# Multi-layer attention and gated-MLP network with adaptive modulation and split-precision projections

A Trainium2 kernel in Tile, and a series of changes to it. Each change is traced through the code, then its result is given.

The kernel pushes 256 rows of width 2048 through projections whose operands are split into a high and a low F32R part; `mm3` forms a product from three PE matmuls accumulating in PSUM. Weights stream through the `wraw`, `wh` and `wl` slots in the order of `PLAN`, normally one chunk of `CK` = 2 row blocks per step. Most other work is written as callbacks: `after` places a function a number of steps ahead, and `through` sends a transpose or a small matmul through the queue `trq` and its evacuation one step later. Large activations rotate through six `b16` slots and small row tiles through eleven `t2` slots. Tile derives the waits from the order in which these callbacks emit reads and writes, so a read must be emitted after the write it needs.

## The inputs

The reference program's inputs, by name, type and shape:

~~~text
x: float32 [1, 256, 2048]
norm_a: float32 [1, 2048]
w_in_a: float32 [1, 2048, 4096]
w_grp_a: float32 [1, 4, 512, 512]
scale_a: float32 [1, 2048]
w_out_a: float32 [1, 2048, 2048]
norm_kv: float32 [2048]
w_k: float32 [2048, 2048]
w_v: float32 [2048, 2048]
norm_b: float32 [1, 2048]
w_in_b: float32 [1, 2048, 8192]
w_out_b: float32 [1, 2048, 2048]
norm_f: float32 [2048]
c_2: float32 [1, 2048]
ada_w_2: float32 [2, 2048, 6144]
ada_b_2: float32 [2, 6144]
norm_g_2: float32 [2, 2048]
a_w_in_2: float32 [1, 2048, 12288]
a_ln_g_2: float32 [1, 4096]
a_ln_b_2: float32 [1, 4096]
a_w_s_2: float32 [1, 16, 128, 128]
a_b_s_2: float32 [1, 16, 128]
a_w_out_2: float32 [1, 4096, 2048]
kv_ada_w_2: float32 [2048, 4096]
kv_ada_b_2: float32 [4096]
kv_norm_g_2: float32 [2048]
kv_w_dkv_2: float32 [2048, 576]
kv_g_kva_2: float32 [512]
kv_w_ukv_2: float32 [512, 4096]
kv_g_kn_2: float32 [128]
kv_g_kr_2: float32 [64]
b_w_in_2: float32 [1, 2048, 2560]
b_g_qa_2: float32 [1, 512]
b_w_uq_2: float32 [1, 512, 3072]
b_g_qn_2: float32 [1, 128]
b_g_qr_2: float32 [1, 64]
b_w_out_2: float32 [1, 2048, 2048]
~~~

## The kernel

This version passes the check below. Parts that the changes do not touch are left out, as marked.

~~~python
import math
from contextlib import ExitStack
import numpy as np
import concourse.bass as bass
import concourse.tile as tile
from concourse import mybir
from concourse._compat import with_exitstack
F32 = mybir.dt.float32
F32R = mybir.dt.float32r
AF = mybir.ActivationFunctionType
OP = mybir.AluOpType
AX = mybir.AxisListType
PSUM = bass.MemoryType.PSUM
P = 128
D = 2048
S = 256
T = 2
NB = 512
KT = D // P
EPS = 1e-6
WINDOWS = (2, 4, 8, 16)
DILATED = ((128, 1), (512, 4), (2048, 16))
NEG = -1e30
CK = 2
LAG = 2
AHEAD = 4
FETCH = 3
_VEC = [
# ... lines 29 to 38 left out
NVEC = _n
@with_exitstack
def tile_kernel(ctx: ExitStack, tc: tile.TileContext, A: dict, out: bass.AP):
# ... lines 42 to 44 left out
    const = ctx.enter_context(tc.tile_pool(name="const", bufs=1))
    big = ctx.enter_context(tc.tile_pool(name="big", bufs=6))
    wp = ctx.enter_context(tc.tile_pool(name="wp", bufs=5))
    t4 = ctx.enter_context(tc.tile_pool(name="t4", bufs=4))
    t2 = ctx.enter_context(tc.tile_pool(name="t2", bufs=11))
    st = ctx.enter_context(tc.tile_pool(name="st", bufs=20))
    acc_p = ctx.enter_context(tc.tile_pool(name="acc", bufs=4, space=PSUM))
    tr_p = ctx.enter_context(tc.tile_pool(name="tr", bufs=2, space=PSUM))
    scx = ExitStack()
    sc_p = scx.enter_context(tc.tile_pool(name="sc", bufs=1, space=PSUM))
    dram = ctx.enter_context(tc.tile_pool(name="dram", bufs=1, space=bass.MemoryType.DRAM))
    phase = {}
    def open_phase(name, bufs):
# ... lines 58 to 60 left out
        phase["pool"] = phase["stack"].enter_context(tc.tile_pool(name=name, bufs=bufs))
        phase["name"] = name
    def B16(dt, name):
        return big.tile([P, 16, 256], dt, tag="b16", name=name)
    def T2(name, dt=F32):
        return t2.tile([P, NB], dt, tag="t2", name=name)
    def ST(name):
        return st.tile([P, 16], F32, tag="st", name=name)
    def PC(name):
        return const.tile([P, 2048], F32, tag="pc", name=name)
    def acc(name):
        return acc_p.tile([P, NB], F32, tag="acc", name=name)
    def trp(name):
        return tr_p.tile([P, 4, P], F32, tag="tr", name=name)
    uid = [0]
    def nm(s):
        uid[0] += 1
        return f"{s}_{uid[0]}"
    PLAN = []
    def plan(W, n0, K=KT, nn=NB, wk0=0, first=(), k0=0):
        k, i = k0, 0
        while k < K:
            n = first[i] if i < len(first) else min(CK, K - k)
            kk = (wk0 + k) % CK
            PLAN.append((W[n0 // nn, (wk0 + k) // CK, :, kk:kk + n, :], n, nn))
            k += n
            i += 1
    def spans(cuts):
        return list(zip((0, *cuts), (*cuts, KT)))
    def plan_pair(W0, n0, W1, n1, *cuts):
        for ka, kb in spans(cuts):
            plan(W0, n0, kb, k0=ka)
            plan(W1, n1, kb, k0=ka)
# ... lines 94 to 97 left out
    GW = 2 * D
    plan(w_in_a, 0, first=(1, 1))
    NFIRST = len(PLAN)
# ... lines 101 to 130 left out
    plan(b_w_in, NB)
    L3 = ["q0", "k0", "k1", "k2", "q1", "k3", "q2", "z1", "q3", "z2", "z3"]
    for kind, hq in L3:
        hq = int(hq)
        if kind == "z":
            plan(b_w_in, NB + hq * NB)
        for b in range(2 if kind != "z" else 0):
            if kind == "q":
                plan(w_uq, (2 * hq + b) * 384, K=4, nn=384)
            else:
                plan(w_ukv, (2 * hq + b) * NB, K=4)
    plan_pair(w_out2, 0, w_out2, NB, 8, 12)
    plan(w_out2, 2 * NB)
    plan(w_out2, 3 * NB)
    vec = const.tile([P, NVEC], F32, name="vec")
    sp.dma_start(vec, A["vecT"])
    xT = B16(F32, "xT")
    def V(name, a=None, b=None):
        lo, hi = _OFF[name]
        if a is None:
            return vec[:, lo:hi]
        return vec[:, lo + a:lo + b]
    ident = const.tile([P, P], F32, name="ident")
    mhalf = const.tile([P, 16], F32, name="mhalf")
    dve.memset(mhalf, -0.5)
    def rstd(ssq, w, n, name):
        ms = ST(nm(name + "_ms"))
        dve.tensor_scalar(ms[:, :w], ssq, 1.0 / n, EPS, op0=OP.mult, op1=OP.add)
        r = ST(nm(name + "_r"))
        pool.tensor_tensor(r[:, :w], ms[:, :w], mhalf[:, :w], op=OP.pow)
        return r
    clk = {"s": 0, "c": 0, "dma": 0, "hi": 0, "ahead": AHEAD, "rate": 0.0, "due": 0.0, "head": 0, "ada": 0}
    tasks = {}
    raws, parts = {}, {}
    def after(d, fn):
        tasks.setdefault(clk["s"] + d, []).append(fn)
    trq, headq, slow = [], [], []
    ready = set()
    def when(d, keys, fn):
        def go():
            if ready.issuperset(keys):
                fn()
            else:
                after(1, go)
        after(d, go)
    def through(d, name, fill, use):
        def go():
            pt = trp(nm(name))
            fill(pt)
            after(1, lambda: use(pt))
        if d:
            after(d, lambda: trq.append(go))
        else:
            trq.append(go)
    def after_each(d, *fns):
        for i, fn in enumerate(fns):
            after(d + i, fn)
    def fetch(c):
        src, nk, nn = PLAN[c]
        if c < NFIRST:
            xs = xk[c]
            sp.dma_start(xT[:, xs, :], A["xT"][:, xs, :])
        w = wp.tile([P, CK * NB], F32, tag="wraw", name=nm("wraw"), bufs=5)
        v = w[:, :nk * nn].rearrange("p (k n) -> p k n", k=nk)
        sp.dma_start(v, src)
        raws[c] = v
    def high(c):
        _, nk, nn = PLAN[c]
        if c < NFIRST:
            xs = xk[c]
            n = xs.stop - xs.start
            dve.tensor_mul(xT[:, xs, :], xT[:, xs, :], V("norm_a")[:, xs].unsqueeze(2).to_broadcast([P, n, 256]))
            act.activation(hH[:, xs, :], xT[:, xs, :], AF.Copy)
        wh = wp.tile([P, CK * NB], F32R, tag="wh", name=nm("wh"))
        h = wh[:, :nk * nn].rearrange("p (k n) -> p k n", k=nk)
        act.activation(h, raws[c], AF.Copy)
        parts[c] = [h]
    def low(c):
        _, nk, nn = PLAN[c]
        if c < NFIRST:
            xs = xk[c]
            dve.tensor_sub(hL[:, xs, :], xT[:, xs, :], hH[:, xs, :].bitcast(F32))
        wl = wp.tile([P, CK * NB], F32R, tag="wl", name=nm("wl"))
        l = wl[:, :nk * nn].rearrange("p (k n) -> p k n", k=nk)
# ... lines 215 to 241 left out
    def end():
        clk["due"] += clk["rate"]
        while clk["due"] >= 1:
            clk["due"] -= 1
            next(ada_gen, None)
    def take():
        c = clk["c"]
        clk["c"] += 1
        return parts.pop(c)
    def mm3(p, hH, hL, k, t, wh, wl, j, nn, start, stop):
        ts = slice(t * P, (t + 1) * P)
        pe.matmul(p[:, :nn], hH[:, k, ts], wh[:, j, :nn], start=start, stop=False)
        pe.matmul(p[:, :nn], hH[:, k, ts], wl[:, j, :nn], start=False, stop=False)
        pe.matmul(p[:, :nn], hL[:, k, ts], wh[:, j, :nn], start=False, stop=stop)
    class Stream:
        def __init__(self, names, H, L, K, order, nn=NB, lag=0):
            self.H, self.L, self.K, self.order, self.nn, self.lag = H, L, K, order, nn, lag
            self.ws = []
            self.names, self.ps = names, [None] * len(names)
        def __len__(self):
            return len(self.order) + self.lag
# ... lines 263 to 277 left out
    def chunks(K, first=()):
# ... lines 279 to 283 left out
        return o
    def proj(hH, hL, K, name, nn=NB, first=()):
        s = Stream([name], hH, hL, K, chunks(K, first), nn)
        for i in range(len(s)):
            s.step(i)
        return s.ps[0]
    def pair_order(*cuts):
        return [(b, k, CK) for ka, kb in spans(cuts) for b in (0, 1) for k in range(ka, kb, CK)]
    def proj2(names, H, L, cuts, done):
# ... lines 293 to 298 left out
        done(1, s.ps[1])
    def split_to(H, L, src):
        act.activation(H, src, AF.Copy)
        dve.tensor_sub(L, src, H.bitcast(F32))
    def transpose_block(src, name):
        pt = trp(nm(name))
        for j in range(4):
            pe.transpose(pt[:, j, :], src[:, j * P:(j + 1) * P], ident)
        return pt
    def tr_then(d, src, name, fn):
        def fill(pt):
            for j in range(4):
                pe.transpose(pt[:, j, :], src[:, j * P:(j + 1) * P], ident)
        through(d, name, fill, fn)
    def bcast_rows(ap, n):
        return bass.AP(tensor=ap.tensor, offset=ap.offset, ap=[[0, P], [1, n]])
    sc = const.tile([P, D], F32, tag="silu_c", name="silu_c")
    ada = {}
    def ada_init():
        sp.dma_start(sc, bcast_rows(A["c_2"][0], D))
        after(2, lambda: act.activation(sc, sc, AF.Silu))
    adaw = (A["ada_w0"], A["ada_w1"])
    gates = []
    for i in range(2):
        gd = dram.tile([1, D], F32, name=f"gate{i}")
        gates.append(gd)
    shd = [dram.tile([1, D], F32, name=f"shift{i}") for i in range(2)]
    shWd = [dram.tile([1, NB], F32, name=f"shiftW{i}") for i in range(2)]
    def store_row(src, dst, name, n=16):
        def cp(pt):
            row = T2(nm(name))
            dve.tensor_copy(row[:n, :P], pt[:n, 0, :])
            after(1, lambda: sp.dma_start(dst[0].rearrange("(k p) -> k p", p=P), row[:n, :P]))
        through(3, name, lambda pt: pe.transpose(pt[:n, 0, :], src, ident), cp)
    done = set()
    def ada_vec(key, W, n0):
        d = const.tile([P, 16], F32, name="ada_" + key)
        ada[key] = d
        bias = V(key + "_b")
        def part(j, half):
            clk["ada"] += 1
            if phase["name"] == "room" and clk["ada"] % 3:
                w = phase["pool"].tile([P, CK * NB], F32, tag="araw", name=nm("araw"))
            else:
                w = wp.tile([P, CK * NB], F32, tag="wraw", name=nm("araw"), bufs=5)
# ... lines 344 to 359 left out
    def ada_shift(i, W):
        d = ST(f"sh_dot{i}")
        def part(q, jp, row):
            clk["ada"] += 1
            w = wp.tile([P, CK * NB], F32, tag="wraw", name=nm("sraw"), bufs=5).rearrange("p (j n) -> p j n", j=2)
# ... lines 365 to 388 left out
    def need(*keys):
        assert done.issuperset(keys), (keys, done)
# ... lines 391 to 394 left out
    xn = big.tile([P, T, D], F32, tag="b16", name="x_nat")
# ... lines 396 to 400 left out
    def x_load(t):
        sp.dma_start(xn[:, t, :], A["x"][0, t * P:(t + 1) * P, :])
    def x_stat(t, j0):
        for j in (j0, j0 + 1):
            act.activation(T2(nm("junk")), xn[:, t, j * NB:(j + 1) * NB], AF.Square,
                           accum_out=ssq[:, 4 * t + j:4 * t + j + 1])
    def ssq_sum(s, name):
        r = ST(nm(name))
        dve.tensor_reduce(r[:, :T], s[:, :T * 4].rearrange("p (t j) -> p t j", t=T), axis=AX.X, op=OP.add)
        return r
    def x_inv():
        ms = ssq_sum(ssq, "ssqx")
        dve.tensor_scalar(ms[:, :T], ms[:, :T], 1.0 / D, EPS, op0=OP.mult, op1=OP.add)
        pool.tensor_tensor(inv[:, :T], ms[:, :T], mhalf[:, :T], op=OP.pow)
    def consts_0():
        sp.dma_start(ident, A["ident"])
        sp.dma_start(band, A["band"])
# ... lines 418 to 422 left out
    def u_evac(g, ps, d):
        us = []
        pH = t4.tile([P, 4, 256], F32R, tag="t4", name=nm("poolH"))
        pL = t4.tile([P, 4, 256], F32R, tag="t4", name=nm("poolL"))
        pooled[g] = (pH, pL)
        def copy():
            for t in range(T):
                u = T2(nm("u"))
                act.activation(u, ps[t], AF.Copy, scale=inv[:, t:t + 1])
                us.append(u)
        def two(pt):
            return pt.rearrange("p a b -> p (a b)").rearrange("p (c t) -> p c t", c=2)
# ... lines 435 to 449 left out
    def gate_grp(g):
# ... lines 451 to 454 left out
        def silu():
            for t in range(T):
                act.activation(sg[t], ps[t], AF.Silu, scale=inv[:, t:t + 1])
        def scale():
            for t in range(T):
                dve.tensor_mul(sg[t], sg[t], sb)
        after_each(1, silu, scale)
        pg = proj(*pooled.pop(g), 4, f"grp{g}")
        def y():
            for t in range(T):
                dve.tensor_mul(sg[t], pg[t], sg[t])
# ... lines 466 to 476 left out
    def consts_1():
        sp.dma_start(m0, A["mask0"].rearrange("p g k -> p (g k)"))
        sp.dma_start(m1, A["mask1"].rearrange("p g k -> p (g k)"))
        sp.dma_start(rope, A["rope1"])
    after(12, consts_1)
    clk["rate"] = 0.3
    x1d = dram.tile([S, D], F32, name="x1d")
# ... lines 484 to 490 left out
        def load():
            for t in range(T):
                sp.dma_start(xbs[t], A["x"][0, t * P:(t + 1) * P, js])
        after(4, load)
        ps = proj(yH, yL, KT, f"oa{j}")
        def add():
            for t in range(T):
                dve.tensor_add(xbs[t], ps[t], xbs[t])
        def square():
            for t in range(T):
                act.activation(ps[t], xbs[t], AF.Square, accum_out=ssq1[:, 4 * t + j:4 * t + j + 1])
        def store():
            for t in range(T):
                sp.dma_start(x1d[t * P:(t + 1) * P, js], xbs[t])
# ... lines 505 to 512 left out
            def lows():
                for tmp, H, L in zip(tmps, (kvH, bH), (kvL, bL)):
                    dve.tensor_sub(L[:, ks, ts], tmp, H[:, ks, ts].bitcast(F32))
# ... lines 516 to 522 left out
    def inv_b():
        invb.append(rstd(ssq_sum(ssq1, "ssq1")[:, :T], T, D, "inv_b"))
    def rope_inv():
        for t in range(T):
            dve.tensor_scalar(rope[:, t], rope[:, t], invb[0][:, t:t + 1], None, op0=OP.mult)
# ... lines 528 to 544 left out
                def out(pt):
                    act.activation(dst(t), pt, AF.Copy)
                    ready.add((key, t))
# ... lines 548 to 551 left out
    vv = big.tile([P, T, D], F32, tag="b16", name="v1")
# ... lines 553 to 558 left out
        def v_evac(ps=ps, hq=hq):
            for t in range(T):
                act.activation(vv[:, t, hq * NB:(hq + 1) * NB], ps[t], AF.Copy, scale=invb[0][:, t:t + 1])
# ... lines 562 to 572 left out
    def head1(d, hq, hh):
# ... lines 574 to 580 left out
        def score(t):
            nk = P * (t + 1)
            ps[t] = sc_p.tile([P, 1024], F32, tag="sc", name=nm("a1sc"))
# ... lines 584 to 586 left out
        def top(t):
# ... lines 588 to 590 left out
            sm[t] = phase["pool"].tile([P, 768], F32, tag="t3", name=nm("a1sm")) if t else T2(nm("a1sm0"))
# ... lines 592 to 594 left out
        def expo(t):
            n = 3 * P * (t + 1)
            act.activation(sm[t][:, :n], sm[t][:, :n], AF.Exp, scale=scale, bias=s[0][:, 2 + t:3 + t],
                           accum_out=s[0][:, 4 + t:5 + t])
# ... lines 599 to 605 left out
        def etr(pt):
            pe.transpose(pt[:, 0, :], sm[0][:, :P], ident)
            pe.transpose(pt[:, 1, :], sm[1][:, :P], ident)
            pe.transpose(pt[:, 2, :], sm[1][:, P:256], ident)
        def ecopy(pt):
            e = x["e"] = T2(nm("a1eT"))[:, :384].rearrange("p (i d) -> p i d", i=3)
            act.activation(e, pt[:, :3, :], AF.Copy)
            through(1, "a1po", pv, norm)
        def pv(po):
            e = x["e"]
            vs = slice(h * P, (h + 1) * P)
            pe.matmul(po[:, 0, :], e[:, 0, :], vv[:, 0, vs], start=True, stop=True)
            pe.matmul(po[:, 1, :], e[:, 1, :], vv[:, 0, vs], start=True, stop=False)
            pe.matmul(po[:, 1, :], e[:, 2, :], vv[:, 1, vs], start=False, stop=True)
        def norm(po):
            if hq in sgs:
                m = T2(nm("mh"))[:, :2 * P].rearrange("p (t d) -> p t d", t=T)
                for t in range(T):
                    dve.scalar_tensor_tensor(m[:, t, :], po[:, t, :], s[0][:, 6 + t:7 + t], sgs[hq][t][:, hs],
                                             op0=OP.mult, op1=OP.mult)
                def fill(pt):
                    for t in range(T):
                        pe.transpose(pt[:, t, :], m[:, t, :], ident)
                through(1, "mgtr", fill, lambda pt: split_to(
                    mH[:, h, :], mL[:, h, :], pt.rearrange("p a b -> p (a b)")[:, :2 * P]))
                return
            if hq not in os_:
                os_[hq] = [T2(nm("mg")) for _ in range(T)]
            for t in range(T):
                act.activation(os_[hq][t][:, hs], po[:, t, :], AF.Copy, scale=s[0][:, 6 + t:7 + t])
            if hh == 3:
                late.append(hq)
        def first():
            score(0)
            after(1, lambda: top(0))
            after(2, lambda: expo(0))
            when(2, [(("q", g, hq), 1) for g in range(3)], second)
        def second():
            score(1)
            after_each(1, lambda: top(1), lambda: (expo(1), add(0)), lambda: add(1))
            through(4, "a1et", etr, ecopy)
        headq.append((clk["s"] + d, [(("q", g, hq), 0) for g in range(3)], 4, first))
    late = []
    HEADS = {0: (5, 11, 17, 23), 1: (5, 11, 17, 23), 2: (5, 9, 13, 17), 3: (5, 9, 13, 17)}
    phase["name"] = "closing"
    for g, hq in L1:
        if (g, hq) == (1, 0):
            open_phase("score", 3)
        if g == 3:
            ps = proj(bH, bL, KT, f"gb{hq}")
            def silu(ps=ps, hq=hq):
                sgs[hq] = [T2(nm("sgb")) for _ in range(T)]
                for t in range(T):
                    act.activation(sgs[hq][t], ps[t], AF.Silu, scale=invb[0][:, t:t + 1])
                if hq in late:
                    after(1, lambda: merge(hq))
            after(1, silu)
        else:
            ps = proj(bH, bL, KT, f"q{g}_{hq}")
            q = t4.tile([P, 4, 256], F32, tag="t4", name=nm("qT"))
            qTs.setdefault(hq, []).append(q)
            rope_block(ps, "qr", ("q", g, hq), lambda t, q=q: q[:, :, t * P:(t + 1) * P])
            if g == 2:
                for hh, d in enumerate(HEADS[hq]):
                    head1(d, hq, hh)
                clk["rate"] = (0.22, 0.22, 0.0, 0.3)[hq]
    def gmod(key, gname):
        g = ada[key]
        dve.scalar_tensor_tensor(g, ada[key], 1.0, V(gname), op0=OP.add, op1=OP.mult)
        return g
    def cols_mul(z, pt, g, j, t):
        ks = slice(4 * j, 4 * j + 4)
        dve.tensor_mul(z[:, ks, t * P:(t + 1) * P], pt, g[:, ks].unsqueeze(2).to_broadcast([P, 4, P]))
    def raw_split(z, H, L, j, t):
        ks, ts = slice(4 * j, 4 * j + 4), slice(t * P, (t + 1) * P)
        split_to(H[:, ks, ts], L[:, ks, ts], z[:, ks, ts])
    class Mod:
        def __init__(self, r, then):
            self.r, self.then = r, then
            self.rb = T2(nm("rb"))[:, :S]
            through(1, "rbc", self.fill, self.copy)
        def fill(self, pt):
            for t in range(T):
                pe.matmul(pt[:, t, :], self.r[t].to_broadcast([P, P]), ident, start=True, stop=True)
        def copy(self, pt):
            act.activation(self.rb, pt[:, :T, :].rearrange("p a b -> p (a b)"), AF.Copy)
            self.then(self)
        def split(self, z, sh, H, L, k):
            tmp = T2(nm("hx")).rearrange("p (a b) -> p a b", a=2)
            dve.tensor_mul(tmp, z[:, k:k + 2, :], self.rb.unsqueeze(1).to_broadcast([P, 2, S]))
            for i in range(2):
                act.activation(H[:, k + i, :], tmp[:, i, :], AF.Identity, bias=sh[:, k + i:k + i + 1])
            def lows():
                for i in range(2):
                    dve.scalar_tensor_tensor(L[:, k + i, :], tmp[:, i, :], sh[:, k + i:k + i + 1],
                                             H[:, k + i, :].bitcast(F32), op0=OP.add, op1=OP.subtract)
            after(1, lows)
        def all(self, d, every, z, sh, H, L):
            for i in range(8):
                if d + int(i * every):
                    after(d + int(i * every), lambda i=i: self.split(z, sh, H, L, 2 * i))
                else:
                    self.split(z, sh, H, L, 2 * i)
    def shifted(ps, r, row):
        for t in range(T):
            dve.scalar_tensor_tensor(ps[t], ps[t], r[t], row, op0=OP.mult, op1=OP.add)
    x3d = dram.tile([S, D], F32, name="x3d")
    z3 = B16(F32, "z3")
    rH, rL = B16(F32R, "x3H"), B16(F32R, "x3L")
    ssq2, ssq3 = [ST(f"ssq_x2{t}") for t in range(T)], [ST(f"ssq_x3{t}") for t in range(T)]
    inv1 = []
    gm0 = []
    class Ob:
        def __init__(self, j, d):
            self.j, self.js = j, slice(j * NB, (j + 1) * NB)
            self.xf = {}
            after(d, self.load) if d else self.load()
        def load(self):
            self.gf = T2(nm("gf"))
            sp.dma_start(self.gf, bcast_rows(A["norm_f"][self.js], NB))
            self.xb = [T2(nm("xb")) for _ in range(T)]
            for t in range(T):
                sp.dma_start(self.xb[t], x1d[t * P:(t + 1) * P, self.js])
        def evac(self, p, t):
            j, xb = self.j, self.xb[t]
            dve.tensor_add(xb, p, xb)
            act.activation(p, xb, AF.Square, accum_out=ssq2[t][:, j:j + 1])
            xf = self.xf[t] = T2(nm("xf"))
            dve.tensor_mul(xf, xb, self.gf)
            act.activation(p, xf, AF.Square, accum_out=ssq3[t][:, j:j + 1])
            after(3, lambda: sp.dma_start(x3d[t * P:(t + 1) * P, self.js], xf))
        def whole(self, ps):
            def out(t, pt):
                cols_mul(z3, pt, gm0[0], self.j, t)
                raw_split(z3, rH, rL, self.j, t)
            def go():
                for t in range(T):
                    self.evac(ps[t], t)
                for t in range(T):
                    tr_then(1 + t, self.xf[t], "x3tr", lambda pt, t=t: out(t, pt))
            after(1, go)
    def stats_f():
        r = []
        for t in range(T):
            s = ST(nm("s23"))
            dve.tensor_reduce(s[:, 0:1], ssq2[t][:, :4], axis=AX.X, op=OP.add)
            dve.tensor_scalar(s[:, 2:3], s[:, 0:1], EPS / D, EPS * EPS, op0=OP.mult, op1=OP.add)
            dve.tensor_reduce(s[:, 1:2], ssq3[t][:, :4], axis=AX.X, op=OP.add)
            dve.scalar_tensor_tensor(s[:, 2:3], s[:, 1:2], 1.0 / D, s[:, 2:3], op0=OP.mult, op1=OP.add)
            r3 = ST(nm("r3"))[:, :1]
            pool.tensor_tensor(r3, s[:, 2:3], mhalf[:, 0:1], op=OP.pow)
            r.append(r3)
            inv1.append(rstd(s[:, 0:1], 1, D, "inv_f"))
        return r
    obs = []
    def ob_gmod():
        need("sh0", "sc0")
        gm0.append(gmod("sc0", "norm_g0"))
    after(12, ob_gmod)
# ... lines 765 to 767 left out
    open_phase("room", 2)
    clk["rate"] = 0.3
    ob = Ob(2, 4)
    ob.whole(proj(mH, mL, KT, "ob2"))
    ob = Ob(3, 4)
    ob.whole(proj(mH, mL, KT, "ob3"))
    hH, hL = B16(F32R, "hgH"), B16(F32R, "hgL")
    vg = []
    bst = [const.tile([P, 8, 6], F32, name=f"bst{t}") for t in range(T)]
    def gv_evac(j, ps, d=1):
        js = slice(j * NB, (j + 1) * NB)
        def gelu():
            if not vg:
                vg.extend(big.tile([P, GW], F32, tag="b16", name=f"vg{t}") for t in range(T))
            for t in range(T):
                act.activation(vg[t][:, js], ps[t], AF.Gelu_apprx_tanh)
        def bn():
            for t in range(T):
                dve.bn_stats(bst[t][:, j, :], vg[t][:, js])
        after_each(d, gelu, bn)
    def row_load(i, to):
        need(f"shW{i}")
        row = T2(nm("shW"))
        sp.dma_start(row, bcast_rows(shWd[i][0], NB))
        to.append(row)
    def norm_f():
        mod0.append(Mod(stats_f(), lambda m: m.all(0, 1.3, z3, ada["sh0"], hH, hL)))
    mod0, row0 = [], []
    after(2, norm_f)
    after(5, lambda: row_load(0, row0))
    ps = proj(rH, rL, KT, "gv0")
    after(1, lambda: shifted(ps, mod0[0].r, row0[0]))
    gv_evac(0, ps, 2)
    clk["rate"] = 0.78
    wsT = PC("wsT")[:, :D].rearrange("p (g t) -> p g t", g=16)
    def load_ws():
        sp.dma_start(wsT, A["wsT"])
    def tri_ws():
        pool.affine_select(wsT, wsT, pattern=[[0, 16], [1, P]], compare_op=OP.is_ge, fill=0.0, base=0,
                           channel_multiplier=-1)
    after(4, load_ws)
    after(8, tri_ws)
    for j in range(1, 8):
        gv_evac(j, proj(hH, hL, KT, f"gv{j}"))
    ln, lnr, lnv = ST("ln"), ST("lnr"), ST("lnv")
    def ln_stats():
        for t in range(T):
            dve.bn_aggr(ln[:, 2 * t:2 * t + 2], bst[t].rearrange("p a b -> p (a b)"))
        for t in range(T):
            dve.tensor_scalar(lnv[:, t:t + 1], ln[:, 2 * t + 1:2 * t + 2], EPS, None, op0=OP.add)
        pool.tensor_tensor(lnr[:, :T], lnv[:, :T], mhalf[:, :T], op=OP.pow)
    after(3, ln_stats)
    b_s = V("b_s")
    def ln_block(j, d):
        js = slice(j * NB, (j + 1) * NB)
        lg, lb = T2(nm("lng")), T2(nm("lnb"))
        def load():
            sp.dma_start(lg, bcast_rows(A["a_ln_g_2"][0, js], NB))
            sp.dma_start(lb, bcast_rows(A["a_ln_b_2"][0, js], NB))
        def norm(t):
            v = vg[t][:, js]
            dve.tensor_scalar(v, v, ln[:, 2 * t:2 * t + 1], lnr[:, t:t + 1], op0=OP.subtract, op1=OP.mult)
            dve.tensor_mul(v, v, lg)
            dve.tensor_add(v, v, lb)
        after_each(d, load, lambda: None, lambda: norm(0), lambda: norm(1))
    def mix_block(j, ps):
        js = slice(j * NB, (j + 1) * NB)
        us = []
        def gelu():
            for t in range(T):
                u = T2(nm("gu"))
                act.activation(u, ps[t], AF.Gelu_apprx_tanh)
                us.append(u)
        def mix(t, pt):
            pm = pt.rearrange("p a b -> p (a b)")
            for g in range(2):
                gs = slice(g * 256, (g + 1) * 256)
                pe.matmul(pm[:, gs], wsT[:, 2 * j + g, :], vg[t][:, js][:, gs], start=True, stop=True)
# ... lines 846 to 854 left out
    def lora_norm(ps, gname, name, pre=lambda: None):
        H = t4_more(name + "H")
        L = t4_more(name + "L")
        s = ST(nm(name + "s"))
        cs, r = [], []
        def copy():
            pre()
            for t in range(T):
                c = T2(nm(name))
                act.activation(c, ps[t], AF.Copy)
                act.activation(ps[t], ps[t], AF.Square, accum_out=s[:, t:t + 1])
                cs.append(c)
        def scale():
            for t in range(T):
                act.activation(cs[t], cs[t], AF.Copy, scale=r[0][:, t:t + 1])
        def gain(t, pt):
            ts = slice(t * P, (t + 1) * P)
            tmp = T2(nm("hx")).rearrange("p (a b) -> p a b", a=4)
            dve.tensor_mul(tmp, pt, V(gname).unsqueeze(2).to_broadcast([P, 4, P]))
            split_to(H[:, :, ts], L[:, :, ts], tmp)
        def tr():
            for t in range(T):
                tr_then(0, cs[t], name + "tr", lambda pt, t=t: gain(t, pt))
# ... lines 878 to 886 left out
    zs = {}
    ssq4 = [ST(f"ssq_x4{t}") for t in range(T)]
    x4d = dram.tile([S, D], F32, name="x4d")
    x5d = dram.tile([S, D], F32, name="x5d")
    class Go:
        def __init__(self, half, j, d):
            self.half, self.j, self.js = half, j, slice(j * NB, (j + 1) * NB)
            after(d, self.load)
        def load(self):
            self.gt = T2(nm("gate"))
            sp.dma_start(self.gt, bcast_rows(gates[0][0, self.js], NB))
            self.xb = [T2(nm("xb")) for _ in range(T)]
            for t in range(T):
                sp.dma_start(self.xb[t], (x4d if self.half else x3d)[t * P:(t + 1) * P, self.js])
        def evac(self, p, t):
            xb, yb = self.xb[t], T2(nm("yb"))
            dve.tensor_mul(yb, p, self.gt)
            if self.half == 0:
                dve.scalar_tensor_tensor(xb, xb, inv1[t][:, 0:1], yb, op0=OP.mult, op1=OP.add)
            else:
                dve.tensor_add(xb, xb, yb)
                act.activation(p, xb, AF.Square, accum_out=ssq4[t][:, self.j:self.j + 1])
            after(3, lambda: sp.dma_start((x5d if self.half else x4d)[t * P:(t + 1) * P, self.js], xb))
        def whole(self, ps):
            def cols(t, pt):
                cols_mul(z1, pt, gms[1], self.j, t)
                raw_split(z1, rH, rL, self.j, t)
                cols_mul(zk, pt, gms[0], self.j, t)
            for t in range(T):
                after(1, lambda t=t: self.evac(ps[t], t))
                if self.half:
                    tr_then(2 + t, self.xb[t], "x4tr", lambda pt, t=t: cols(t, pt))
    def stats_4():
        r = []
        for t in range(T):
            s = ST(nm("s4"))
            dve.tensor_reduce(s[:, 0:1], ssq4[t][:, :4], axis=AX.X, op=OP.add)
            dve.tensor_scalar(s[:, 1:2], s[:, 0:1], 1.0 / D, EPS, op0=OP.mult, op1=OP.add)
            r4 = ST(nm("r4"))[:, :1]
            pool.tensor_tensor(r4, s[:, 1:2], mhalf[:, 0:1], op=OP.pow)
            r.append(r4)
        return r
    def gz_evac(j, ps, gH, gL):
        js = slice(j * NB, (j + 1) * NB)
        jj = j % 4
        z = [T2(nm("gz")) for _ in range(T)]
        def silu():
            for t in range(T):
                act.activation(z[t], ps[t], AF.Silu)
        def mul():
            for t in range(T):
                dve.tensor_mul(z[t], z[t], vg[t][:, js])
        after_each(1, silu, mul)
        for t in range(T):
            ts = slice(t * P, (t + 1) * P)
            tr_then(4 + t, z[t], "gytr", lambda pt, ts=ts: split_to(gH[:, 4 * jj:4 * jj + 4, ts], gL[:, 4 * jj:4 * jj + 4, ts], pt))
    ln_block(0, 4)
    gms = []
    for half in range(2):
        clk["rate"] = 0.5
        for jj in range(4):
            j = 4 * half + jj
            if jj < 3:
                ln_block(j + 1, 9)
            mix_block(j, proj(hH, hL, KT, f"gu{j}"))
        gH, gL = B16(F32R, f"gyH{half}"), B16(F32R, f"gyL{half}")
        clk["rate"] = 0.75
        for jj in range(4):
            gz_evac(4 * half + jj, proj(hH, hL, KT, f"gz{4 * half + jj}"), gH, gL)
        clk["rate"] = 0.4
        if half == 0:
            for j in range(4):
                go = Go(0, j, 4)
                if j == 3:
                    ln_block(4, 4)
                go.whole(proj(gH, gL, KT, f"go0{j}"))
            need("ga0")
    zk, z1 = B16(F32, "zk"), B16(F32, "z1")
    rH, rL = B16(F32R, "x5H"), B16(F32R, "x5L")
    def go_gmod():
        need("kvsh", "kvsc", "sh1", "sc1")
        gms.extend((gmod("kvsc", "kv_norm_g"), gmod("sc1", "norm_g1")))
    after(8, go_gmod)
# ... lines 970 to 973 left out
    go.whole(proj(gH, gL, KT, "go13"))
    clk["rate"] = 0.0
    for _ in ada_gen:
        assert False
    kvH, kvL = B16(F32R, "kv2H"), B16(F32R, "kv2L")
    hH, hL = B16(F32R, "h2H"), B16(F32R, "h2L")
    more = const.tile([P, 2, 4, 256], F32R, tag="silu_c", name="more")
    spare = [more[:, 0], more[:, 1]]
    def t4_more(name, dt=F32R):
        if spare:
            return spare.pop(0)
        return t4.tile([P, 4, 256], dt, tag="t4", name=nm(name))
# ... lines 986 to 997 left out
    def rope_gain():
        for i in range(2):
            for t in range(T):
                dve.tensor_mul(rt[:, i, t, 0, :], rope2[:, t, 0, :], gr[:, i, :])
                dve.tensor_mul(rt[:, i, t, 1, 0:32], rope2[:, t, 1, 0:32], gr[:, i, 32:64])
                dve.tensor_mul(rt[:, i, t, 1, 32:64], rope2[:, t, 1, 32:64], gr[:, i, 0:32])
    scx.close()
    open_phase("score", 3)
    sd_p = ctx.enter_context(tc.tile_pool(name="sd", bufs=2, space=PSUM))
    mod1, row1 = [], []
    def norm_4():
        def then(m):
            m.all(0, 1.2, zk, ada["kvsh"], kvH, kvL)
            m.all(10, 1.2, z1, ada["sh1"], hH, hL)
        mod1.append(Mod(stats_4(), then))
    after(2, norm_4)
    after(5, lambda: row_load(1, row1))
    after(10, consts_2)
    after(14, rope_gain)
    ps = proj(rH, rL, KT, "cq")
    qc = lora_norm(ps, "g_qa", "cq", lambda: shifted(ps, mod1[0].r, row1[0]))
    dkv = proj(kvH, kvL, KT, "dkv")
    cH, cL = lora_norm(dkv, "g_kva", "ckv")
    pk = acc("dkr")
    wh = wl = None
    for k0 in (0, KT // 2):
        begin()
        if k0 == 0:
            wh, wl = take()
        for k in range(k0, k0 + KT // 2):
            pe.matmul(pk[:64, :256], wh[:, k, :], kvH[:, k, :], start=k == 0, stop=False)
            pe.matmul(pk[:64, :256], wl[:, k, :], kvH[:, k, :], start=False, stop=False)
            pe.matmul(pk[:64, :256], wh[:, k, :], kvL[:, k, :], start=False, stop=k == KT - 1)
        end()
    kr = {"k": []}
    def kr_copy():
        kr["raw"] = T2("kr_raw")
        act.activation(kr["raw"][:64, :256], pk[:64, :256], AF.Copy)
    def kr_tr(pt):
        for t in range(T):
            pe.transpose(pt[:, t, :64], kr["raw"][:64, t * P:(t + 1) * P], ident[:64, :64])
    def kr_stat(pt):
        kr["s"] = ST("kr_s")
        kc = T2(nm("krc"))
        for t in range(T):
# ... lines 1043 to 1047 left out
    def kr_rstd():
        kr["r"] = rstd(kr["s"][:, :T], T, 64, "kr")
# ... lines 1050 to 1057 left out
    def kr_tr2(pt):
        for t in range(T):
            pe.transpose(pt[:64, t, :], kr["k"][t][:, 128:192], ident)
    def kr_out(pt):
        act.activation(krT.rearrange("p (t n) -> p t n", t=T), pt[:64, :T, :], AF.Copy)
        ready.update((("kr", 0), ("kr", 1)))
# ... lines 1064 to 1068 left out
    def q_block(hq):
        qs = [phase["pool"].tile([P, 4, 192], F32, tag="t3", name=nm("q2")) for _ in range(T)]
# ... lines 1071 to 1073 left out
            def copy():
                for t in range(T):
                    p2 = ps[t][:, :384].rearrange("p (h d) -> p h d", h=2)
                    act.activation(qs[t][:, 2 * b:2 * b + 2, :], p2, AF.Copy)
                    jk = T2(nm("junk"))[:, :384].rearrange("p (h d) -> p h d", h=2)
                    act.activation(jk, p2, AF.Square)
                    dve.tensor_reduce(s[:, 4 * t + 2 * b:4 * t + 2 * b + 2], jk[:, :, :P], axis=AX.X, op=OP.add)
                    dve.tensor_reduce(s[:, 8 + 4 * t + 2 * b:8 + 4 * t + 2 * b + 2], jk[:, :, P:], axis=AX.X, op=OP.add)
            after(1, copy)
        for b in range(2):
            part(b, proj(qcH, qcL, 4, f"uq{hq}{b}", nn=384))
        def norm():
            dve.tensor_scalar(s[:, 8:16], s[:, 8:16], float(P // 64), None, op0=OP.mult)
            rr.append(rstd(s[:, :16], 16, P, "q2r"))
        def nope():
            for t in range(T):
                n = T2(nm("q2n"))
                dve.tensor_mul(n.rearrange("p (h d) -> p h d", h=4), qs[t][:, :, :P],
                               rr[0][:, 4 * t:4 * t + 4].unsqueeze(2).to_broadcast([P, 4, P]))
                ns.append(n)
        def ropes(t):
            a = T2(nm("q2a"))
            a4 = a.rearrange("p (c h d) -> p c h d", c=2, h=4)
            q4 = qs[t][:, :, P:]
            dve.tensor_mul(q4, q4, rr[0][:, 8 + 4 * t:12 + 4 * t].unsqueeze(2).to_broadcast([P, 4, 64]))
            dve.tensor_mul(a4[:, 0], q4, rt[:, 1, t, 0].unsqueeze(1).to_broadcast([P, 4, 64]))
            for o, i in ((0, 32), (32, 0)):
                dve.tensor_mul(a4[:, 1, :, o:o + 32], q4[:, :, i:i + 32],
                               rt[:, 1, t, 1, o:o + 32].unsqueeze(1).to_broadcast([P, 4, 32]))
            dve.tensor_add(a[:, :256], a[:, :256], a[:, 256:])
            as_.append(a)
        def ntr(t):
            def out(pt):
                act.activation(qs_[hq][0][:, :, t * P:(t + 1) * P], pt, AF.Copy, scale=V("g_qn"))
                ready.add(("qn", hq, t))
            tr_then(0, ns[t], "q2tr", out)
        def rtr(t):
            def fill(pr):
                for h in range(4):
                    pe.transpose(pr[:64, h, :], as_[t][:, h * 64:(h + 1) * 64], ident)
            def out(pr):
                act.activation(qs_[hq][1][:, :, t * P:(t + 1) * P], pr[:64], AF.Copy)
                ready.add(("qr", hq, t))
            through(0, "q2rt", fill, out)
        def tiles():
            qs_[hq] = (t4_more("qnT", dt=F32), t4_more("qrT", dt=F32)[:64])
        after_each(2, norm, nope, lambda: (ntr(0), ropes(0)), lambda: (tiles(), ntr(1), ropes(1)),
                   lambda: rtr(0), lambda: rtr(1))
    vv = big.tile([P, T, D], F32, tag="b16", name="v2")
    kT = B16(F32, "kT2")
    def ukv_pair(hq):
        kn = [T2(nm("kn")) for _ in range(T)]
        ks = ST(nm("kss"))
        def part(b, ps):
            h0 = 2 * (2 * hq + b) * P
            jks = []
            def keys():
                for t in range(T):
                    p4 = ps[t].rearrange("p (h d) -> p h d", h=4)
                    act.activation(kn[t][:, b * 256:(b + 1) * 256].rearrange("p (h d) -> p h d", h=2),
                                   p4[:, 0::2, :], AF.Copy)
                    jk = T2(nm("junk"))[:, :256].rearrange("p (h d) -> p h d", h=2)
                    act.activation(jk, p4[:, 0::2, :], AF.Square)
                    jks.append(jk)
            def vals():
                for t in range(T):
                    p4 = ps[t].rearrange("p (h d) -> p h d", h=4)
                    act.activation(vv[:, t, h0:h0 + 256].rearrange("p (h d) -> p h d", h=2), p4[:, 1::2, :], AF.Copy)
                    dve.tensor_reduce(ks[:, 4 * t + 2 * b:4 * t + 2 * b + 2], jks[t], axis=AX.X, op=OP.add)
            after_each(1, keys, vals)
        for b in range(2):
            part(b, proj(cH, cL, 4, f"ukv{hq}{b}"))
        r = []
        def norm():
            for t in range(T):
                k4 = kn[t].rearrange("p (h d) -> p h d", h=4)
                dve.tensor_mul(k4, k4, r[0][:, 4 * t:4 * t + 4].unsqueeze(2).to_broadcast([P, 4, P]))
# ... lines 1151 to 1153 left out
            def out(pt, t=t):
                act.activation(kT[:, 4 * hq:4 * hq + 4, t * P:(t + 1) * P], pt, AF.Copy, scale=V("g_kn"))
                ready.add(("kn", hq, t))
# ... lines 1157 to 1161 left out
    def head2(d, hq, hh):
# ... lines 1163 to 1166 left out
        def score():
            psc = x["psc"] = sd_p.tile([P, 4, P], F32, tag="sd", name=nm("a3sc")).rearrange("p a b -> p (a b)")
# ... lines 1169 to 1186 left out
        def etr(pt):
            for i in range(3):
                pe.transpose(pt[:, i, :], x["sm"][:, i * P:(i + 1) * P], ident)
# ... lines 1190 to 1195 left out
        def pv():
            e = x["e"]
            po = x["po"] = sd_p.tile([P, 4, P], F32, tag="sd", name=nm("a3po"))
# ... lines 1199 to 1201 left out
            pe.matmul(po[:, 1, :], e[:, 2, :], vv[:, 1, vs], start=False, stop=True)
        def norm():
            sz = zs[hq]
            for t in range(T):
# ... lines 1206 to 1212 left out
        def start():
            score()
            after_each(1, top, expo)
            through(3, "a3et", etr, ecopy)
# ... lines 1217 to 1227 left out
    class O2:
        def __init__(self, j, d):
            self.js = slice(j * NB, (j + 1) * NB)
            after(d, self.load)
# ... lines 1232 to 1237 left out
        def evac(self, p, t):
            xb, yb = self.xb[t], T2(nm("yb"))
            dve.tensor_mul(yb, p, self.gt)
            dve.tensor_add(xb, xb, yb)
            sp.dma_start(out[0, t * P:(t + 1) * P, self.js], xb)
        def whole(self, ps):
            for t in range(T):
                after(1 + t, lambda t=t: self.evac(ps[t], t))
# ... lines 1246 to 1316 left out
_DIRECT = ["x", "scale_a", "norm_f", "c_2", "a_ln_g_2", "a_ln_b_2", "kv_g_kr_2", "b_g_qr_2"]
_WEIGHTS = ["w_in_a", "w_grp_a", "w_out_a", "w_k", "w_v", "w_in_b", "w_out_b", "a_w_in_2", "a_w_out_2",
            "kv_w_ukv_2", "b_w_in_2", "b_w_out_2"]
def _tiles(w, nn=NB):
    k, n = w.shape
    return np.ascontiguousarray(w.reshape(k // (CK * P), CK, P, n // nn, nn).transpose(3, 0, 2, 1, 4))
def _ada_tiles(w):
    return np.ascontiguousarray(w.T.reshape(-1, P, 2, D // 2).transpose(0, 2, 1, 3))
def _shift_tiles(w):
    return np.ascontiguousarray(w.T.reshape(2, 2, P, 4, NB).transpose(3, 0, 2, 1, 4))
def build(arrays):
    import concourse.bacc as bacc
    nc = bacc.Bacc("TRN2", target_bir_lowering=False, num_devices=1, dynamic_dma_scratch_size=1024)
    aps = {k: nc.dram_tensor("in_" + k, a.shape, mybir.dt.from_np(a.dtype), kind="ExternalInput").ap()
           for k, a in arrays.items()}
    out = nc.dram_tensor("out_0", (1, S, D), F32, kind="ExternalOutput").ap()
# ... lines 1333 to 1351 left out
~~~

## The check

Each version is built for the chip and then run in the instruction-level simulator with its race detector on. The run must end, and the outputs must be finite and agree with the reference within bounds. A version can fail by a data race (a PSUM bank conflict among them), a semaphore race, a deadlock, NaN or inf, wrong values, a read of memory that it has not written, or a refusal by the build. The simulator fills memory that was never written with NaN and refuses most reads of bytes that still belong to an earlier tile. Tile gives a tile its slot at its first write; tiles of one tag take their slots in the order in which the code first writes them, while other ready work may be reordered; a deadlock over slots is found when the kernel is built.

## Change 1, to the kernel above

~~~diff
--- before.py
+++ after.py
@@ -680,8 +680,8 @@
         ks, ts = slice(4 * j, 4 * j + 4), slice(t * P, (t + 1) * P)
         split_to(H[:, ks, ts], L[:, ks, ts], z[:, ks, ts])
     class Mod:
-        def __init__(self, r, then):
-            self.r, self.then = r, then
+        def __init__(self, r):
+            self.r = r
             self.rb = T2(nm("rb"))[:, :S]
             through(1, "rbc", self.fill, self.copy)
         def fill(self, pt):
@@ -689,7 +689,6 @@
                 pe.matmul(pt[:, t, :], self.r[t].to_broadcast([P, P]), ident, start=True, stop=True)
         def copy(self, pt):
             act.activation(self.rb, pt[:, :T, :].rearrange("p a b -> p (a b)"), AF.Copy)
-            self.then(self)
         def split(self, z, sh, H, L, k):
             tmp = T2(nm("hx")).rearrange("p (a b) -> p a b", a=2)
             dve.tensor_mul(tmp, z[:, k:k + 2, :], self.rb.unsqueeze(1).to_broadcast([P, 2, S]))
@@ -702,10 +701,7 @@
             after(1, lows)
         def all(self, d, every, z, sh, H, L):
             for i in range(8):
-                if d + int(i * every):
-                    after(d + int(i * every), lambda i=i: self.split(z, sh, H, L, 2 * i))
-                else:
-                    self.split(z, sh, H, L, 2 * i)
+                after(d + int(i * every), lambda i=i: self.split(z, sh, H, L, 2 * i))
     def shifted(ps, r, row):
         for t in range(T):
             dve.scalar_tensor_tensor(ps[t], ps[t], r[t], row, op0=OP.mult, op1=OP.add)
@@ -791,7 +787,8 @@
         sp.dma_start(row, bcast_rows(shWd[i][0], NB))
         to.append(row)
     def norm_f():
-        mod0.append(Mod(stats_f(), lambda m: m.all(0, 1.3, z3, ada["sh0"], hH, hL)))
+        mod0.append(Mod(stats_f()))
+        mod0[0].all(4, 1.4, z3, ada["sh0"], hH, hL)
     mod0, row0 = [], []
     after(2, norm_f)
     after(5, lambda: row_load(0, row0))
@@ -1006,10 +1003,9 @@
     sd_p = ctx.enter_context(tc.tile_pool(name="sd", bufs=2, space=PSUM))
     mod1, row1 = [], []
     def norm_4():
-        def then(m):
-            m.all(0, 1.2, zk, ada["kvsh"], kvH, kvL)
-            m.all(10, 1.2, z1, ada["sh1"], hH, hL)
-        mod1.append(Mod(stats_4(), then))
+        mod1.append(Mod(stats_4()))
+        mod1[0].all(4, 1.4, zk, ada["kvsh"], kvH, kvL)
+        mod1[0].all(15, 1.4, z1, ada["sh1"], hH, hL)
     after(2, norm_4)
     after(5, lambda: row_load(1, row1))
     after(10, consts_2)
~~~

The change removes the `then` callback from `Mod` and has `norm_f` and `norm_4` queue `all` at fixed delays of 4 and 15 steps with spacing 1.4. Two things are to be checked: whether `Mod.copy` writes `rb` before the first `split` reads it, and whether each `split` and its `lows` write their blocks of `hH`, `hL`, `kvH` and `kvL` before the matmuls that read them.

`after(2, norm_4)` is queued just before `cq`. The `rbc` entry joins `trq` one step later and `copy` follows at least one step after that, in step 4 if nothing waits. The first `split` of `zk` stands at 2 + 4 = 6, so the queue may cost one step and `rb` is still written first. This place does not decide.

For `zk`, `lows` runs in steps 7, 8, 9, 11, 12, 14, 15, 16, and `dkv` reads its eight chunks in steps 9 to 16, each in time if a step's callbacks come before its matmuls. For `z1`, block pair i is split at 17 + int(1.4·i): 17, 18, 19, 21, 22, 24, 25, 26, with `lows` one step later. `cq`, `dkv` and the `pk` loop use 8 + 8 + 2 = 18 steps. The projection that `plan(b_w_in, NB)` plans, the last one before `L3`, comes next and reads `hH` and `hL` in steps 19 to 26.

Even if `after(n)` fires as the nth step opens, pair 5 is read in step 24, while its `lows` comes in step 25. That matmul on `h2L` is emitted before its writer, on `b16` bytes still belonging to an earlier tile.

Verdict: it reads memory that it has not written, or goes out of bounds.

Result: the version read memory that it had not written, or went out of bounds.

~~~text
RuntimeError: Attempt to read data for sbuf tensor h2L_13970 (id: 2475) accessed memory that's potentially conflicting with
  - x5L_13218 (line 64, id: 2346)
~~~

## Change 2, to the kernel above

~~~diff
--- before.py
+++ after.py
@@ -805,8 +805,8 @@
     def tri_ws():
         pool.affine_select(wsT, wsT, pattern=[[0, 16], [1, P]], compare_op=OP.is_ge, fill=0.0, base=0,
                            channel_multiplier=-1)
-    after(4, load_ws)
-    after(8, tri_ws)
+    after(20, load_ws)
+    after(28, tri_ws)
     for j in range(1, 8):
         gv_evac(j, proj(hH, hL, KT, f"gv{j}"))
     ln, lnr, lnv = ST("ln"), ST("lnr"), ST("lnv")
@@ -915,7 +915,7 @@
             for t in range(T):
                 after(1, lambda t=t: self.evac(ps[t], t))
                 if self.half:
-                    tr_then(2 + t, self.xb[t], "x4tr", lambda pt, t=t: cols(t, pt))
+                    tr_then((2 if self.j == 3 else 3) + t, self.xb[t], "x4tr", lambda pt, t=t: cols(t, pt))
     def stats_4():
         r = []
         for t in range(T):
~~~

The change moves `load_ws` and `tri_ws` to steps 20 and 28 and starts the `x4tr` transposes one step later for every second-half `Go` block except the last. Two things are to be checked: whether `wsT` is loaded and masked before the matmuls in `mix_block` read it, and whether the longer-lived `xb` tiles leave the `t2` tag a slot order without deadlock.

`load_ws` and `tri_ws` are queued after `gv0` has been projected. The loop `for j in range(1, 8)` then runs seven projections of eight chunks, 56 steps, so callbacks at 20 and 28 both fire inside it. `mix_block(0, ...)` is called only after `gu0`, another eight steps, and its `mix` holds the matmuls that read `wsT`. In code order the DMA write, the in-place `affine_select` and the matmuls therefore still follow one another, and Tile makes each wait for the one ahead.

In the second half, `evac` runs in step 1 and queues the `x5d` store of `xb` for step 4. The transposes for `j` below 3 now join `trq` in steps 3 and 4, no later than the step that already held `xb`. When the next `load` writes `gt` and two `xb`, also a step-4 callback if the left-out calls keep the delay of 4 that the first half shows, the old pair and these three make five of the eleven `t2` slots.

The transposes write `tr`, `cols` writes `b16` tiles, and the store writes DRAM. None of the readers that release `xb` writes a `t2` tile, and free slots remain for a `row` that a `store_row` evacuation ahead of them in `tr` may need, so no circle can close. Block `j` = 2 is still followed by the eight steps of `go13`, so its `cols` also stays ahead of `cq`.

Verdict: it passes the check.

Result: the version passed the check.

## Change 3, to the kernel above

~~~diff
--- before.py
+++ after.py
@@ -915,7 +915,7 @@
             for t in range(T):
                 after(1, lambda t=t: self.evac(ps[t], t))
                 if self.half:
-                    tr_then(2 + t, self.xb[t], "x4tr", lambda pt, t=t: cols(t, pt))
+                    tr_then((2 if self.j == 3 else 3) + t, self.xb[t], "x4tr", lambda pt, t=t: cols(t, pt))
     def stats_4():
         r = []
         for t in range(T):
~~~

The change queues the `x4tr` transposes one step later for every second-half `Go` block except `j == 3`. Two things are to be checked: whether `cols` has written all blocks of `z1`, `zk`, `rH` and `rL` before the `cq` projection and the `Mod` splits read them, and whether the `t2` slots held by `xb` until the later transposes come free for the tiles first written after them.

`whole` queues both `evac` calls for step 1 and, for `j` below 3, now queues the transposes for steps 3 and 4; `cols` follows each one step after it leaves `trq`. With no wait that is steps 4 and 5 of the next projection, which has eight steps. Even `j == 2` is followed by all of `go13`, so its blocks 8 to 11 of `z1`, `zk`, `rH` and `rL` are written before `cq` begins. The block `j == 3` keeps steps 2 and 3, giving `cols` in steps 3 and 4 of `cq`, while `cq` first reads row block 12 with its seventh chunk. The `Mod` splits come after `norm_4` and reach those columns later still.

Each `xb` is written by `load`, updated in `evac` and stored to `x5d` by a callback three steps after `evac`, in step 4. With no wait in `trq`, transposes in steps 3 and 4 do not outlast that step. `gt` and both `yb` are finished in step 1, so the old pair plus the next `gt` and `xb` pair occupy five of eleven slots.

The transposes need `tr`, `cols` needs `b16`, and the store needs DRAM. None of them writes a `t2` tile, and free slots remain for a `row` that a `store_row` evacuation ahead of them in `tr` may need.

Verdict: it passes the check.

Result: the version passed the check.
